# A change to a kernel

A Trainium2 kernel in Tile. Each change is traced through the code before it is run; then its result is given, and at the end why.

## The inputs

From the reference program:

~~~python
D_MODEL = 1024
BATCH = 1
SEQ = 1024
DEPTH = 2
CTX_LEN = 256
GRID_W = 64
N_MIXERS = 3
EPS = 1e-6
D_FF = 4 * D_MODEL
ATTN_HEADS = 8
ATTN_HD = D_MODEL // ATTN_HEADS // 2
ATTN_VD = 2 * ATTN_HD
QK_COLS = ATTN_HEADS * 2 * ATTN_HD
V_COLS = ATTN_HEADS * ATTN_VD
Q_BLOCK = 128
ROPE_BASE = 10000.0
S5_GROUP = 16
S5_GROUPS = D_MODEL // S5_GROUP
S5_STATE = 64
S5_CHUNK = 128
LRU_BW = 256
LRU_WIDTH = ((4 * D_MODEL // 3 + LRU_BW - 1) // LRU_BW) * LRU_BW
LRU_BLOCKS = LRU_WIDTH // LRU_BW
LRU_C = 8.0
CONV_W = 4
CONV_LEFT = 2
kernel_name = "hybrid_diffattn_s5_rglru_ctxprefix"
~~~

The reference program's inputs, by name, type and shape:

~~~text
x: float32 [1, 1024, 1024]
c: float32 [1, 1024]
ctx: float32 [1, 256, 1024]
c_ctx: float32 [1024]
ada_w: float32 [2, 1024, 6144]
ada_b: float32 [2, 6144]
norm_g: float32 [2, 4, 1024]
mlp_w1: float32 [2, 1024, 4096]
mlp_w2: float32 [2, 4096, 1024]
attn_w_qkv: float32 [1, 1024, 3072]
attn_w_o: float32 [1, 1024, 1024]
attn_lambda: float32 [1, 4, 64]
attn_subln: float32 [1, 128]
s5_a_re: float32 [1, 2, 64, 64]
s5_a_im: float32 [1, 2, 64, 64]
s5_b_re: float32 [1, 2, 64, 64, 16]
s5_b_im: float32 [1, 2, 64, 64, 16]
s5_c_re: float32 [1, 2, 64, 16, 64]
s5_c_im: float32 [1, 2, 64, 16, 64]
s5_log_dt: float32 [1, 2, 64]
s5_d: float32 [1, 1024]
s5_w_glu: float32 [1, 1024, 2048]
lru_w_in: float32 [0, 1024, 3072]
lru_conv_w: float32 [0, 4, 1536]
lru_conv_b: float32 [0, 1536]
lru_w_gate: float32 [0, 2, 2, 6, 256, 256]
lru_b_gate: float32 [0, 2, 2, 1536]
lru_a_param: float32 [0, 2, 1536]
lru_w_out: float32 [0, 1536, 1024]
~~~

## The kernel

This version passes the check below. Parts that the changes do not touch are left out, as marked.

~~~python
import numpy as np
import concourse.bass as bass
import concourse.tile as tile
from concourse import mybir
F32 = mybir.dt.float32
F32R = mybir.dt.float32r
I32 = mybir.dt.int32
AF = mybir.ActivationFunctionType
ALU = mybir.AluOpType
AX = mybir.AxisListType
KB = 256
EPS = 1e-6
# ... lines 13 to 52 left out
class Prog:
    def __init__(self, tc, I, out, dbg=None, stop=None):
        self.tc, self.nc, self.I, self.out = tc, tc.nc, I, out
# ... lines 56 to 72 left out
    def bank(self, i, n=512):
        return self.PS[:, i * 512 : i * 512 + n]
# ... lines 75 to 81 left out
    def drain(self):
        while self.bg:
            self.step()
    def stages(self, fns, gap=None):
        at = max([self.epi_at] + [at + len(f) for at, f in self.epi]) if gap is None else self.epi_at
# ... lines 87 to 109 left out
    def rms(self, src, junk):
        st = self.stat.next()
        self.nc.scalar.activation(junk, src, AF.Square, scale=1.0 / 32, accum_out=st[:, 0:1])
# ... lines 113 to 116 left out
        nc, I = self.nc, self.I
# ... lines 118 to 266 left out
    def to_feature(self, tiles, A, B, hi, lo, banks, tmps, k, eng=None, act=False, whole=False):
        nc = self.nc
        b = banks.next()
        n = 128 * len(tiles)
        for i, t in enumerate(tiles):
# ... lines 272 to 286 left out
    def v_norm(self, xs):
        tiles = []
        for x in xs:
            for sl in range(2):
                r = self.rms(x[:, sl], self.f0(4.5, 1024))
                self.nc.gpsimd.tensor_scalar(x[:, sl], x[:, sl], r, 1.0, ALU.mult, ALU.mult)
                tiles.append(x[:, sl])
        return tiles
    def phase_v(self):
        nc, I = self.nc, self.I
# ... lines 297 to 299 left out
        banks = [Ring([self.bank(i) for i in b]) for b in ((4, 6), (4, 6, 7), (4, 6, 7))]
        proj = Ring([self.bank(i) for i in range(4)])
# ... lines 302 to 314 left out
        def feature(g, k, eng=None):
            m = 1 if g == 2 else 0
            self.to_feature(tiles[g], A[:, m], B[:, m], self.hT[g][0], self.hT[g][1], banks[g], tmps[g], k, eng, k % 2 == 1)
# ... lines 318 to 328 left out
        tiles = [self.v_norm(self.x0)]
        acc = self.bank(5)
        for q in range(4):
            for seg, bank, ws in zip((1, 0), (5, 7), self.quarter0 if q == 0 else [None] * 2):
                self.ada_quarter(ws or self.ada_quarter_load(0, seg, q), 0, seg, q, self.bank(bank))
# ... lines 334 to 342 left out
        tiles.append(self.v_norm(self.x_load(1)))
# ... lines 344 to 348 left out
        tiles.append(self.v_norm(self.x_load(2)))
# ... lines 350 to 365 left out
                if nb and n == 1:
                    queries = self.b_start()
                if nb and n:
                    next(queries, None)
                self.step(6 if nb and n else 7)
        self.drain()
        for _ in queries:
            pass
    def proj_weights(self, h, T):
        wq = self.I["attn_w_qkv"][0].rearrange("(k p) n -> p k n", p=128)
        raw = shaped(self.raw.next(), (8, 128))
        self.dma(raw, wq[:, :, 1024 * T + 128 * h : 1024 * T + 128 * h + 128])
        wt = []
        def split(half):
            hi, lo = self.wr.next()
            self.split(hi, lo, raw[:, 4 * half : 4 * half + 4], self.nc.gpsimd)
            wt.extend((hi[:, j], lo[:, j]) for j in range(4))
            return wt
        return split
    def proj_group(self, h, T, g, wt, bank=None):
        nc = self.nc
        n, c0 = self.G_TOK[g], (256, 768, 0)[g]
        b = (self.qb.next() if bank is None else bank)[:, 0:n]
        scale = 1.0 if T else -0.125
        t = slice(c0 - 256, c0 + 256)
        hT = self.hT[g]
        q, sw, qc, s = self.rq, self.rs, self.rc, self.stg[:, :, 0:n]
        def product(k):
            return lambda: self.mm3(b, wt[k][0], wt[k][1], hT[0][:, k], hT[1][:, k], k == 0, k == 7)
        def out():
            dst = self.Kd if T else self.Qd
            self.dma(dst[h % 2, :, :, c0 : c0 + n].rearrange("l p n -> p l n"), s.bitcast(F32))
        def direct():
            nc.scalar.activation(s[:, 0], b, AF.Copy, scale=scale)
            nc.vector.scalar_tensor_tensor(s[:, 1], b, scale, s[:, 0].bitcast(F32), ALU.mult, ALU.subtract)
            out()
        def evac():
            nc.scalar.activation(q, b, AF.Copy, scale=scale)
            nc.vector.scalar_tensor_tensor(qc, b, scale, self.cosT[:, t], ALU.mult, ALU.mult)
            for j in range(4):
                self.dma(sw[32 * j : 32 * j + 32], q[32 * (j ^ 1) : 32 * (j ^ 1) + 32])
        def sine():
            nc.gpsimd.tensor_tensor(sw, sw, self.sinT[:, t], ALU.mult)
        def add():
            nc.vector.tensor_tensor(qc, qc, sw, ALU.add)
        def store():
            self.split(s[:, 0], s[:, 1], qc)
            out()
        return [product(k) for k in range(8)], [direct] if g == 2 else [evac, None, sine, add, store]
    def lam_setup(self):
        nc, I = self.nc, self.I
        t, pr = self.fv(0, 256), self.fv(1, 2, 64)
        self.dma(t, I["attn_lambda"].rearrange("o a b -> o (a b)").to_broadcast((128, 256)))
        t4 = shaped(t, (2, 2, 64))
        nc.vector.tensor_tensor(pr, t4[:, :, 0], t4[:, :, 1], ALU.mult)
        st = self.lamc = self.cst.tile([128, 12], F32, name="lamc")
        nc.vector.tensor_reduce(st[:, 0:2], pr, AX.X, ALU.add)
        nc.scalar.activation(st[:, 2:4], st[:, 0:2], AF.Exp)
        nc.scalar.activation(st[:, 4:6], st[:, 2:4], AF.Ln)
        nc.vector.tensor_tensor(st[:, 4:6], st[:, 0:2], st[:, 4:6], ALU.subtract)
        nc.vector.tensor_scalar(st[:, 4:6], st[:, 4:6], 1.0, None, ALU.add)
        nc.vector.tensor_tensor(st[:, 2:4], st[:, 2:4], st[:, 4:6], ALU.mult)
        nc.vector.tensor_tensor(st[:, 6:7], st[:, 3:4], st[:, 2:3], ALU.subtract)
        nc.vector.tensor_scalar(st[:, 6:7], st[:, 6:7], -0.2, None, ALU.add)
        self.neglam = st[:, 6:7]
        self.dma(st[:, 7:8], I["attn_subln"].rearrange("o e -> e o"))
        nc.vector.tensor_scalar(st[:, 7:8], st[:, 7:8], 0.8, None, ALU.mult)
        self.sg = st[:, 7:8]
        self.ones = st[:, 8:9]
        nc.vector.memset(self.ones, 1.0)
    TERMS = ((0, 0), (0, 1), (1, 0))
    def scores(self, u, Q, K):
        mm = self.nc.tensor.matmul
        def tiles(qs, *parts):
            for n, (i, j) in enumerate(self.TERMS):
                for c, k0, k1, o in parts:
                    rows = slice(64 * c, 64 * c + 64)
                    mm(self.PS[:, o : o + k1 - k0], Q[rows, i, qs], K[j][rows, k0:k1], start=n == 0, stop=n == 2)
        if u == 0:
            for t in range(2):
                tiles(slice(128 * t, 128 * t + 128), (0, 0, 256, 512 * t), (1, 0, 256, 1024 + 512 * t))
            return
# ... lines 448 to 454 stand in the diff
        ts = self.nc.vector.tensor_scalar
        if u == 0:
            for t in range(2):
                for c in range(2):
                    i = 512 * t + 1024 * c
                    ts(p[c][:, 256 * t : 256 * t + 256], self.PS[:, i : i + 256], 1.0, None, ALU.mult, ALU.min,
                       accum_out=sm[:, 2 * t + c : 2 * t + c + 1])
        else:
            for c in range(2):
                ts(p[c], self.PS[:, 1280 * c : 1280 * c + 1280], 1.0, None, ALU.mult, ALU.min, accum_out=sm[:, c : c + 1])
    def exps(self, u, c, p, sm, s0, sn):
        nc = self.nc
        if u == 0:
            for t in range(2):
                x = p[c][:, 256 * t : 256 * t + 256]
                nc.scalar.activation(x, x, AF.Exp, bias=sm[:, 2 * t + c : 2 * t + c + 1], scale=-1.0,
                                     accum_out=(sn if c else s0)[:, t : t + 1])
        else:
            nc.scalar.activation(p[c], p[c], AF.Exp, bias=sm[:, c : c + 1], scale=-1.0,
                                 accum_out=sn[:, 0:1] if c else s0[:, u + 1 : u + 2])
    def combine(self, u, p, s0, sn):
        v = self.nc.vector
        for t in range(2 if u == 0 else 1):
            q = t if u == 0 else u + 1
            v.reciprocal(sn[:, 2:3], sn[:, t : t + 1])
            v.scalar_tensor_tensor(sn[:, 3:4], s0[:, q : q + 1], sn[:, 2:3], self.neglam, ALU.mult, ALU.mult)
            k = slice(256 * t, 256 * t + 256) if u == 0 else slice(0, 1280)
            v.scalar_tensor_tensor(p[0][:, k], p[1][:, k], sn[:, 3:4], p[0][:, k], ALU.mult, ALU.add)
    def w_part(self, u, w, n, tb):
        if u == 0:
            for kt in range(2):
                for t in range(2):
                    self.nc.tensor.transpose(tb[:, 256 * kt + 128 * t : 256 * kt + 128 * t + 128],
                                             w[:, 256 * t + 128 * kt : 256 * t + 128 * kt + 128], self.ident)
            return shaped(tb, (2, 256)), self.wT[0][:, 0:2], self.wT[1][:, 0:2]
        k0, k1 = ((0, 4), (4, 6), (6, 10))[n]
        for kt in range(k0, k1):
            self.nc.tensor.transpose(tb[:, 128 * (kt - k0) : 128 * (kt - k0) + 128],
                                     w[:, 128 * kt : 128 * kt + 128], self.ident)
        qs = slice(128 * ((u - 1) % 2), 128 * ((u - 1) % 2) + 128)
        return shaped(tb[:, 0 : 128 * (k1 - k0)], (k1 - k0, 128)), self.wT[0][:, k0:k1, qs], self.wT[1][:, k0:k1, qs]
    def w_evac(self, tb, hi, lo, direct):
        nc = self.nc
        if direct:
            nc.scalar.activation(hi, tb, AF.Copy)
            nc.vector.tensor_tensor(lo, tb, hi.bitcast(F32), ALU.subtract)
        else:
            m, n = tb.shape[1:]
            t = shaped(self.wraw.next()[:, 0 : m * n], (m, n))
            nc.scalar.activation(t, tb, AF.Copy)
            nc.gpsimd.tensor_scalar(hi, t, 1.0, 0.0, ALU.mult, ALU.add)
            nc.gpsimd.tensor_tensor(lo, t, hi.bitcast(F32), ALU.subtract)
    def manual(self):
        nc = self.nc
        return self.tc.manual_schedule(engines={nc.tensor.engine, nc.vector.engine, nc.scalar.engine, nc.gpsimd.engine})
    AHEAD = {0: ((1, 2), (1, 0)), 2: ((1, 1),), 3: ((0, 2),), 5: ((0, 0),), 7: ((0, 1),)}
    def b_start(self):
        self.rq, self.rs, self.rc = self.fv(0, 512), self.fv(2, 512), self.fv(4, 512)
        self.cosT, self.sinT = self.wv(8, 1024), self.wv(12, 1024)
        self.raw = Ring([self.wv(0, 1024), self.wv(4, 1024)])
        self.wr = Ring([(self.rv(4 * i, 4, 128), self.rv(4 * i + 2, 4, 128)) for i in range(3)])
        self.stg = self.rv(12, 2, 512)
        self.qb = Ring([self.bank(i) for i in (4, 5)])
        splits = [self.proj_weights(0, 1), self.proj_weights(0, 0)]
        self.dma(self.cosT, self.I["cos_t"])
        self.dma(self.sinT, self.I["sin_t"])
        post = []
        for split, T in zip(splits, (1, 0)):
            split(0)
            wt = split(1)
            for g in (2, 0, 1):
                products, rest = self.proj_group(0, T, g, wt)
                for f in products:
                    f()
                for f in post:
                    f()
                rest[0]()
                post = rest[2:]
                yield
        for f in post:
            f()
    def phase_b(self):
        nc, mm = self.nc, self.nc.tensor.matmul
        p0 = Ring([self.view(self.F1, 5 * i, (1280,)) for i in range(2)])
        p1 = self.view(self.F1, 10, (1280,))
        self.wraw = Ring([self.view(self.F1, 15 + 2 * i, (512,)) for i in range(3)])
        o = self.fv(6, 256)
        sq = self.adat
        self.raw = Ring([self.wv(0, 1024)])
        Kr = Ring([self.view(self.R1, 5 * i, (1280,)) for i in range(4)])
        Vr = Ring([self.rv(36 + 5 * i, 10, 128) for i in range(3)] + [self.view(self.R1, 20, (10, 128))])
        Qr = Ring([self.rv(51 + 2 * i, 2, 256) for i in range(2)])
        self.wT = self.rv(16, 10, 256), self.rv(26, 10, 256)
        pb = self.bank(6)
        loaded = {}
        def load_k(h, c):
            K = loaded[h, "k", c] = Kr.next()
            for k0, k1 in ((0, 256), (256, 1280)):
                self.dma(K[:, k0:k1].bitcast(F32), self.Kd[h % 2, c, :, k0:k1])
# ... lines 554 to 562 left out
        def values(h, pair):
            V = loaded[h, "v"]
            last = 2 if pair == 0 else 10
            for kt in range(last):
                self.mm3(pb[:, 0:256], V[0][:, kt], V[1][:, kt], self.wT[0][:, kt], self.wT[1][:, kt],
                         kt == 0, kt == last - 1)
        hst = self.fv(7, 3, 8, 10)
        def pair_out(h, pair):
            d = o7[pair % 2] if h == 7 else o
            nc.scalar.activation(d, pb[:, 0:256], AF.Copy)
# ... lines 573 to 575 left out
        def pair_sums(h, pair):
            for i in range(2):
                mm(pb[:, 256 + i : 257 + i], sq[:, 128 * i : 128 * i + 128], self.ones, start=True, stop=True)
            nc.scalar.activation(hst[:, 1, h, 2 * pair : 2 * pair + 2], pb[:, 256:258], AF.Copy)
# ... lines 580 to 587 left out
        def norm_rows(h):
            nc.tensor.transpose(pb[0:10, 384:512], hst[:, 2, h], self.ident)
            rT = nrb[0:10, 0:128]
            nc.scalar.activation(rT, pb[0:10, 384:512], AF.Copy)
# ... lines 592 to 617 left out
        def norm7(pair):
            b = pb[:, 256:512]
# ... lines 620 to 642 left out
        def beside7(u):
# ... lines 644 to 648 left out
            for g, k0, k1 in {0: ((2, 0, 6),), 1: ((0, 0, 3),), 2: ((0, 3, 6),), 3: ((1, 0, 3),), 4: ((1, 3, 6),)}.get(u, ()):
                c0 = (256, 768, 0)[g]
                for j in range(2):
                    self.dma(self.oT[g][j][:, k0:k1].bitcast(F32),
                             self.on[k0:k1, j, :, c0 : c0 + self.G_TOK[g]].rearrange("k p n -> p k n"))
        def wo_group(i):
            g = 2 if i > 7 else i // 4
            c0 = 128 * (i - self.G_TILES[g][0])
            b = self.bank(i - 6 if 6 < i < 8 else 7)
            def product(k):
                hh, hl = (t[:, k, c0 : c0 + 128] for t in self.oT[g])
                return lambda: self.mm3(b, hh, hl, wt6[k][0], wt6[k][1], k == 0, k == 5)
            def out():
                wsum = wsums.next()
                nc.scalar.activation(wsum, b, AF.Copy)
                self.dma(self.wod[i], wsum)
            return [product(k) for k in range(6)], [out]
        wo_order = [8, 9] + list(range(8))
        self.qb = Ring([self.bank(7)])
        load_k(0, 0)
        load_k(0, 1)
        load_q(0, 0)
        load_q(0, 1)
        load_v(0)
        units = [(h, u) for h in range(8) for u in range(9)]
        prev, todo, sums, post, tail, run7 = None, [], [], [], [], []
        split = self.proj_weights(1, 1)
        split(0)
        wts = {1: split(1)}
        def next_post():
            f = post.pop(0) if post else None
            if f:
                f()
        ready = []
        def evac():
            while ready:
                self.w_evac(*ready.pop(0))
        with self.manual():
            for n in range(72 + 5):
                h, u = units[n] if n < 72 else (8, 9)
                front = n < 72
                groups = []
                pv = todo.pop(0)[1:] if todo and todo[0][0] == n else None
                late = pv and pv[1]
                parts = 3 if prev and prev[1] else 1 if prev else 0
                if front and n - 6 >= 9 and (n - 6) % 9 < 5 and (n - 6) // 9 < 7:
                    for x in {0: (0, 1), 4: ()}.get((n - 6) % 9, ((n - 6) % 9 + 1,)):
                        norm_load((n - 6) // 9 - 1, x)
                if h == 7 and u > 5:
                    load6(u)
                if front:
                    K = loaded[h, 'k', 0], loaded[h, 'k', 1]
                    pair = (u + 1) // 2
                    Q = loaded[h, pair]
                    s0 = hst[:, 0, h]
                    p, sn, sm = (p0.next(), p1), self.stat.next(), self.stat.next()
                    if u == 5 and h < 7:
                        load_v(h + 1)
                        load_k(h + 1, 0)
                    if u == 6 and h < 7:
                        load_k(h + 1, 1)
                    if u % 2 == 0 and u < 8 and (h, pair + 1) not in loaded:
                        load_q(h, pair + 1)
                    if h < 7:
                        groups = [self.proj_group(h + 1, *a, wts[a[0]], self.bank(4) if u == 0 and i == 0 else None)
                                  for i, a in enumerate(self.AHEAD.get(u, ()))]
                    if len(groups) == 2:
                        for f in groups[0][0] + groups[0][1]:
                            f()
                    self.scores(u, Q, K)
                    if u == 8 and h < 7:
                        load_q(h + 1, 0)
                        load_q(h + 1, 1)
                    self.maxima(u, p, sm)
                if front:
                    if h < 7:
                        if u == 0:
                            qsplit = self.proj_weights(h + 1, 0)
                        if u == 5 and h < 6:
                            ksplit = self.proj_weights(h + 2, 1)
                if 65 <= n < 75:
                    groups = [wo_group(wo_order[n - 65])]
                fills = [[], [], []]
                if h >= 7 and groups:
                    fills = [groups[0][0][i : i + 2] for i in (0, 2, 4)]
                elif groups:
                    fills = [groups[-1][0][i:j] for i, j in (((0, 4), (4, 8), (8, 8)) if u == 3 else ((0, 3), (3, 6), (6, 8)))]
                if h < 7 and u in (2, 5, 7):
                    for f in fills[0]:
                        f()
                    fills = fills[1:] + [[]]
                if pv:
                    values(*pv)
                for part in range(3):
                    if part < parts:
                        tb = pb[:, 256:512] if part == 1 else self.bank(7 if part == 2 and not groups else 5)
                        t = self.w_part(prev[1], prev[2], part, tb)
                        ready.append((*t, part == 0))
                    if not late or part == 2:
                        evac()
                    if part == 1:
                        next_post()
                    if front and part < 2:
                        self.exps(u, part, p, sm, s0, sn)
                    if front and part == 1:
                        self.combine(u, p, s0, sn)
                    if late and part == 1:
                        evac()
                    if part == 0:
                        todo7, run7 = run7, []
                        for f in todo7:
                            f.pop(0)()
                            if f:
                                run7.append(f)
                    if part == (2 if n < 73 else 0):
                        while sums and sums[0][0] <= n:
                            sums.pop(0)[1]()
                    for f in fills[part]:
                        f()
                if pv:
                    pair_out(*pv)
                    sums.append((n + 1, lambda a=pv: pair_sums(*a)))
                    if pv[0] == 7:
                        tail.append((n + 1, pv[1]))
                next_post()
                if groups:
                    rest = groups[-1][1]
                    rest[0]()
                    post += rest[1:]
                if h < 7 and u in (0, 2):
                    wts[0] = qsplit(u // 2)
                if h < 6 and u in (6, 7):
                    wk = ksplit(u - 6)
                if u == 8 and h < 6:
                    wts[1] = wk
                if front and u % 2 == 0:
                    todo.append((n + 2, h, pair))
                prev = (h, u, p[0]) if front else None
                if 0 < h < 8:
                    if u == 3:
                        newton = norm_calc(h - 1)
                    elif u == 4:
                        newton()
                    elif u == 5:
                        norm_rows(h - 1)
                if h < 8 and n - 6 >= 9 and (n - 6) % 9 < 5 and (n - 6) // 9 < 7:
                    norm_pair((n - 6) // 9 - 1, (n - 6) % 9)
                if n == 72:
                    self.raw = Ring([self.wv(8, 1024), self.wv(12, 1024)])
                    self.wo_raws = [self.wo_load(3, 0), self.wo_load(0, 1)]
                if n == 60:
                    wload6(0)
                if n == 62:
                    wload6(1)
                    wload6(2)
                    wsplit6(0)
                if h == 7:
                    beside7(u)
                    if u > 5:
                        norm6(u)
                if tail and tail[0][0] == n:
                    run7.append(list(norm7(tail.pop(0)[1])))
    def exp_exact(self, out, x, tmp, bits):
        v = self.nc.vector
        v.tensor_scalar(out, x, -87.0, 88.0, ALU.max, ALU.min)
        v.tensor_scalar(tmp, out, float(1.0 / np.log(2.0)), MAGIC, ALU.mult, ALU.add)
        v.tensor_scalar(tmp, tmp, -MAGIC, None, ALU.add)
        for c in LN2:
            v.scalar_tensor_tensor(out, tmp, -c, out, ALU.mult, ALU.add)
        v.tensor_scalar(tmp, tmp, 127.0, float(2.0**23), ALU.add, ALU.mult)
        v.tensor_copy(bits.bitcast(I32), tmp)
        v.tensor_scalar(tmp, out, 1.0 / 40320, 1.0 / 5040, ALU.mult, ALU.add)
        for f in (720, 120, 24, 6, 2, 1, 1):
            v.tensor_tensor(tmp, tmp, out, ALU.mult)
            v.tensor_scalar(tmp, tmp, 1.0 / f, None, ALU.add)
        v.tensor_tensor(out, tmp, bits, ALU.mult)
    def wrap(self, x, tmp):
        v = self.nc.vector
        v.tensor_scalar(tmp, x, float(1.0 / TWO_PI), MAGIC, ALU.mult, ALU.add)
# ... lines 828 to 831 left out
    def s5_prep(self):
        nc, I = self.nc, self.I
        v = nc.vector
        tt, ts = v.tensor_tensor, v.tensor_scalar
        fv = self.f0
        sm = Ring([fv( 0.25 * i, 64) for i in range(18)])
        flat = lambda n: I[n][0].rearrange("d g p -> (d g) p")
        ar, ai, ld = sm.next(), sm.next(), sm.next()
# ... lines 840 to 842 left out
        t0, t1, t2, t3 = sm.next(), sm.next(), sm.next(), sm.next()
# ... lines 844 to 846 left out
        zr, zi, e1, e8 = sm.next(), sm.next(), sm.next(), sm.next()
        ts(zr, ar, dt, None, ALU.mult)
        ts(zi, ai, dt, None, ALU.mult)
        self.exp_exact(e1, zr, t0, t1)
        ts(zr, zr, 8.0, None, ALU.mult)
# ... lines 852 to 854 left out
        sn, cs = sm.next(), sm.next()
        ts(t0, zi, 0.25, None, ALU.mult)
        tt(t1, t0, t0, ALU.mult)
        for out, cf in ((sn, (1 / 362880, -1 / 5040, 1 / 120, -1 / 6, 1.0)), (cs, (1 / 40320, -1 / 720, 1 / 24, -0.5, 1.0))):
            ts(out, t1, cf[0], cf[1], ALU.mult, ALU.add)
            for c in cf[2:]:
                tt(out, out, t1, ALU.mult)
                ts(out, out, c, None, ALU.add)
        tt(sn, sn, t0, ALU.mult)
        for _ in range(2):
            tt(t0, sn, sn, ALU.mult)
            tt(sn, sn, cs, ALU.mult)
            ts(sn, sn, 2.0, None, ALU.mult)
            ts(cs, t0, -2.0, 1.0, ALU.mult, ALU.add)
        ts(zi, zi, 8.0, None, ALU.mult)
        self.wrap(zi, t0)
        lr, li = sm.next(), sm.next()
        tt(lr, e1, cs, ALU.mult)
        tt(li, e1, sn, ALU.mult)
        den, cr, ci = sm.next(), sm.next(), sm.next()
# ... lines 875 to 878 left out
        ts(t1, lr, -1.0, None, ALU.add)
# ... lines 880 to 896 left out
        for h in range(2):
# ... lines 898 to 900 left out
            ts(shaped(pc[rows, :], (32, 2)), z, PHASE, None, ALU.mult)
# ... lines 902 to 914 left out
        def rotate():
            for c in (slice(0, 8), slice(8, 16)):
                ts(tmp, r1[:, c, 1], -1.0, None, ALU.mult)
# ... lines 918 to 922 left out
        ts(r1[:, :, 0], r1[:, :, 0], -1.0, None, ALU.mult)
        ts(r1[:, :, 1], r1[:, :, 1], -1.0, None, ALU.mult)
# ... lines 925 to 931 left out
        ta, tb = fv(24.5, 64, 16), fv(28.5, 64, 16)
# ... lines 933 to 938 left out
        tt(tb, bi, cib, ALU.mult)
        tt(half(0), ta, tb, ALU.subtract)
        yield
        tt(ta, bi, crb, ALU.mult)
        tt(tb, br, cib, ALU.mult)
        tt(half(1), ta, tb, ALU.add)
# ... lines 945 to 956 left out
        for m in (1, 2, 4):
# ... lines 958 to 960 left out
            ta, tb = fv(36.5, m, 2, 64), fv(38.5, m, 2, 64)
            tt(ta, pr[:, src], fr, ALU.mult)
            tt(tb, pi[:, src], fi, ALU.mult)
            tt(pr[:, dst], ta, tb, ALU.subtract)
            tt(ta, pr[:, src], fi, ALU.mult)
            tt(tb, pi[:, src], fr, ALU.mult)
            tt(pi[:, dst], ta, tb, ALU.add)
# ... lines 968 to 989 left out
        nc, I = self.nc, self.I
# ... lines 991 to 1092 left out
    def phase_c(self):
        nc, I = self.nc, self.I
# ... lines 1095 to 1101 left out
        yb = Ring([self.bank(i) for i in range(4)])
        tb = Ring([self.bank(5), self.bank(6)])
        order = (2, 0, 1)
        def finish(g, i, y):
# ... lines 1106 to 1108 left out
            def s0():
                self.tile_dma(x0, i, x)
                st = self.stat.next()
                nc.scalar.activation(b, y, AF.Square, scale=1.0 / 32, accum_out=st[:, 1:2])
                nc.scalar.activation(b, a, AF.Square, scale=1.0 / 32, accum_out=st[:, 0:1])
# ... lines 1114 to 1126 left out
        def feature(g, k, tmps=tmps):
            m = 1 if g == 2 else 0
            return self.to_feature([t[i] for i in self.G_TILES[g]], A[:, m], B[:, m], self.hT[g][0], self.hT[g][1],
                                   tb, tmps, k, nc.vector if g == 1 and k % 2 else None, k % 2 == 1)
# ... lines 1131 to 1135 left out
        for nb in range(2):
# ... lines 1137 to 1144 left out
            for g in order:
                for i in self.G_TILES[g]:
# ... lines 1147 to 1149 left out
                    k0 = 0 if nb else 6
                    for k in range(k0, 8):
                        self.mm3(y, hh[:, k], hl[:, k], wt[k][0], wt[k][1], k == k0, k == 7)
# ... lines 1153 to 1238 left out
    def pair_products(self, w, B, mb, tmps, emit):
# ... lines 1240 to 1242 left out
        sums = {"S4": ("S2", 0, 1), "S3": ("S1", 1, 1), "A12": ("A11", 0, 0)}
        alone = "P1" in w
        for n, x, bank in self.PRODUCTS:
            b = banks[bank]
# ... lines 1247 to 1290 left out
    def mlp0_head(self):
        B = self.B = self.blocks()
        raw, ring = Ring([self.wv(8 + 2 * i, 512) for i in range(4)]), Ring([self.rv(48 + 4 * i, 2, 512) for i in range(4)])
        mb = Ring([self.bank(i) for i in (4, 7, 0, 1, 2, 3)])
# ... lines 1295 to 1308 left out
    def mlp0_up(self):
# ... lines 1310 to 1312 left out
        acc, mb = self.bank(3), Ring([self.bank(i) for i in (0, 1, 2, 4, 5, 6, 7)])
# ... lines 1314 to 1330 left out
        self.drain()
    def mlp0_start(self):
# ... lines 1333 to 1341 left out
        self.yb = Ring([self.PS[:, x : x + 1024] for x in (2048, 3072, 0)])
        self.bg = [self.s5_phases(40), self.s5_tables(40, 0, self.bank(3), self.bank(2))]
# ... lines 1344 to 1365 left out
    def mlp0_down(self):
# ... lines 1367 to 1371 left out
        self.drain()
# ... lines 1373 to 1415 left out
    def m0_tile(self, i):
# ... lines 1417 to 1419 left out
        y, junk = self.yacc[i], self.PS[:, 1024:2048]
# ... lines 1421 to 1423 left out
        def squares(z, o, row, eng):
            nc.scalar.activation(junk, z, AF.Square, scale=1.0 / 32, accum_out=ms)
# ... lines 1426 to 1428 left out
        def first(z=y, eng=pool):
            if eng is v and i < 7:
                v.tensor_tensor(w, z, G, ALU.mult)
                nc.scalar.activation(junk, z, AF.Square, scale=1.0 / 32, accum_out=ms)
# ... lines 1433 to 1451 left out
    def rms2(self, src, eps=EPS):
        nc = self.nc
        st = self.stat.next()
        for h in range(2):
            nc.scalar.activation(self.bank(3), src[:, 512 * h : 512 * h + 512], AF.Square, scale=1.0 / 32,
                                 accum_out=st[:, h : h + 1])
# ... lines 1458 to 1460 left out
    def s5(self):
# ... lines 1462 to 1467 left out
        r = self.PS[:, 1536:1856]
# ... lines 1469 to 1472 left out
        ts = [[(self.fv(x, 2, 2, 160), self.fv((12.5, 20)[d], 2, 2, 160)) for x in ((5, 29.5), (15, 17.5))[d]] for d in range(2)]
# ... lines 1474 to 1504 left out
        xbank = [self.PS[:, 848 * d : 848 * d + 688] for d in range(2)]
# ... lines 1506 to 1515 left out
        def rotate(n, d, js=(0, 1)):
            Ps, Pc = phs[(2 * n + d) % 3]
            b = xbank[d]
            for j in js:
                t = ts[d][n % 2][j]
# ... lines 1521 to 1526 left out
        def scan(n, d, cs=(0, 1)):
            for c in cs:
                t1, t2 = (t[:, c].rearrange("p x n -> p (x n)") for t in ts[d][n % 2])
                v.tensor_tensor_scan(t2, r, t1, 0.0, ALU.mult, ALU.add)
        def back(eng, n, d, j):
# ... lines 1532 to 1536 left out
            t2 = ts[d][n % 2][1][:, :, :, h]
            eng.tensor_tensor(o, t2, Ps[:, :, :, h] if j else bcast(Pc[:, :, h], 1, 2), ALU.mult)
        def ybank(n, *dims):
            return bass.AP(self.PS.tensor, self.PS.offset + 2048 + 1024 * (n % 2), [list(self.PS.ap[0]), [256, 4]] + [list(d) for d in dims])
        def ypart(n, i):
            x = 2048 + 1024 * (n % 2) + 256 * i
            return self.PS[:, x : x + 128]
        def accum(n, i=0):
            x = 2176 + 1024 * (n % 2) + 256 * i
            return self.PS[:, x : x + 128]
        def yout(n, i):
            return self.PS[:, 512 * i : 512 * i + 128] if n == 15 else ypart(n, i)
# ... lines 1549 to 1569 left out
        def gelu_half(h):
# ... lines 1571 to 1573 left out
            y = lambda *dims: bass.AP(self.PS.tensor, self.PS.offset + 64 * h, [list(self.PS.ap[0]), [512, 4]] + [list(d) for d in dims])
# ... lines 1575 to 1580 left out
        def tr(kb, g, n=0):
            for i in range(4):
                o = self.PS[:, 512 * i + 128 + 128 * g : 512 * i + 256 + 128 * g] if kb == 7 else ypart(n, i)
                nc.tensor.transpose(o, ggs[kb % 2][:, 4 * g + i].rearrange("p g c -> p (g c)"), self.ident)
        def tr_out(kb, g, n=0):
            b = ybank(n, (1, 128))
            if kb == 7:
                b = bass.AP(self.PS.tensor, self.PS.offset + 128 + 128 * g, [list(self.PS.ap[0]), [512, 4], [1, 128]])
# ... lines 1589 to 1591 left out
        tiles = {i: self.m0_tile(i) for i in range(4, 8)}
        for i in range(4, 8):
            tiles[i][0]()
# ... lines 1595 to 1599 left out
        with self.manual():
            part = lambda i, *ks: [tiles[i][k]() for k in ks]
# ... lines 1602 to 1605 left out
            tiles[4][1](y, v)
            act.activation(U[:, :, 160:192], U[:, :, 0:32], AF.Copy)
            turn(0)
            part(4, ROOT)
            phase(0, 0)
            part(4, RES, SECOND, ROOT)
# ... lines 1612 to 1614 left out
            tiles[5][1](y, v)
            part(5, ROOT)
            self.transposed(1, 2)
            self.transposed(1, 3)
            part(4, MOD)
            part(5, RES, SECOND, ROOT)
            phase(0, 1)
            part(5, MOD)
            y = self.mlp0_last(6)
            tiles[6][1](y, v)
            part(6, ROOT)
            turn(2)
            part(6, RES, SECOND, ROOT)
            y = self.mlp0_last(7)
            part(6, MOD)
            tiles[7][1](y, v)
            part(7, ROOT, RES, SECOND)
            trig(0, 0)
            part(7, ROOT, MOD)
# ... lines 1634 to 1642 left out
            for n in range(17):
# ... lines 1644 to 1661 left out
                if run:
                    rotate(n, 0, (1,))
                    t1, t2 = ts[0][n % 2]
# ... lines 1665 to 1679 left out
                if run:
                    rotate(n, 1)
                    t1, t2 = ts[1][n % 2]
# ... lines 1683 to 1770 left out
    def glu_first(self, t, b):
        tk = slice(128 * t, 128 * t + 128)
        hh, hl = self.gT[0]
        for k in range(4):
            _, hi, lo = self.gluw[k // 2]
            self.mm3(self.bank(b), hh[:, k, tk], hl[:, k, tk], hi[:, k % 2], lo[:, k % 2], k == 0, False)
    def glu(self):
        nc, I = self.nc, self.I
# ... lines 1779 to 1781 left out
        for _ in self.rows_out(1, self.bank(3)):
# ... lines 1783 to 1785 left out
        yb = Ring([self.bank(i) for i in (0, 1, 2, 4)])
        self.raw = Ring([self.wv(x, 1024) for x in (12, 8, 4, 0)])
        self.hT = self.gT
        spare = [self.hv(64 + 4 * i, 1024).bitcast(F32) for i in range(4)]
        for g in range(2):
            for nb in range(4):
# ... lines 1792 to 1801 left out
                tiles = range(4 * g, 4 * g + 4)
                bs = dict(zip(tiles, (self.bank(b) for b in (7, 4, 5, 6)))) if first else {t: yb.next() for t in tiles}
                hh, hl = self.gT[g]
                tk = lambda t: slice(128 * (t % 4), 128 * (t % 4) + 128)
                for t in tiles:
# ... lines 1807 to 1814 left out
            if g == 0:
                self.glu_done(0, y1, G, spare, tmps, Ring([self.bank(6), self.bank(7)]))
        self.advance()
        self.glu_done(1, y1, G, [self.fv(36, 1024)] + spare[1:], tmps, Ring([self.bank(3)]))
    def glu_done(self, g, y1, G, xs, tmps, tb):
# ... lines 1820 to 1835 left out
        tiles = range(4 * g, 4 * g + 4)
        for t, x in zip(tiles, xs):
            finish(t, x)
        feature = lambda k, tmps: self.to_feature([y1[t] for t in tiles], A, B, *self.hT[g], tb, tmps, k,
# ... lines 1840 to 1844 left out
    RUNS = ((0, True), (1, True), (0, False), (1, False), (0, False), (1, True), (0, False))
    ALONE = 8
    def mlp1_up(self):
# ... lines 1848 to 1852 left out
        mb = Ring([self.bank(i) for i in banks])
# ... lines 1854 to 1912 left out
    def mlp1_start(self):
        free = self.banks1[:4]
        self.sets = [[self.bank(i) for i in x] for x in (free, [i for i in range(8) if i not in free])]
# ... lines 1916 to 1940 left out
    def mlp1_prep(self, s):
# ... lines 1942 to 1944 left out
        if s >= 4:
            k1, k3 = (k[fp] for k in self.K)
            if n == 1:
                tt(k1, b, k1, ALU.subtract)
            elif n in (2, 6):
                tt(k1, k3, k1, ALU.subtract)
            elif n == 4:
                tt(k3, k3, b, ALU.subtract)
            b = k3 if n in (3, 4, 5) else k1
        self.ops[s] = self.halves(a, self.slots.next()), self.halves(b, self.slots.next())
    def mlp1_down(self):
# ... lines 1956 to 1963 left out
        def products(s, t):
            n, fp = divmod(s, 16)
            a, w = self.ops[s]
            bank, new = self.RUNS[n]
            tk = slice(128 * t, 128 * t + 128)
            self.mm3(self.sets[bank][t], a[:, 0, tk], a[:, 1, tk], w[:, 0], w[:, 1], new and fp == 0, fp == 15,
# ... lines 1970 to 1998 left out
    def mlp1_done(self, t, y, b, late=None):
# ... lines 2000 to 2004 left out
        act.activation(junk[t % 4], y[:, hs[1]], AF.Square, scale=1.0 / 32, accum_out=st[:, 1:2])
# ... lines 2006 to 2009 left out
        act.activation(junk[t % 4], first, AF.Square, scale=1.0 / 32, accum_out=st[:, 0:1])
# ... lines 2011 to 2023 left out
    def run(self):
        tc = self.tc
        pool = lambda name, **kw: tc.tile_pool(name=name, bufs=1, **kw)
        with pool("cst") as self.cst, pool("psp", space=bass.MemoryType.PSUM) as psp, \
             pool("drp", space=bass.MemoryType.DRAM) as drp, pool("hp") as hp:
            dt = lambda name, *shape: drp.tile(list(shape), F32, name=name)
            self.PS = psp.tile([128, 4096], F32, name="PS")
# ... lines 2031 to 2049 left out
            self.misc = Ring([self.bank(i) for i in range(6, 8)])
# ... lines 2051 to 2100 left out
            with pool("k1") as k1, pool("k3") as k3, pool("f5") as fp, pool("r5") as rp:
                self.K1, self.K3 = k1.tile([128, 32 * KB], F32, name="K1"), k3.tile([128, 32 * KB], F32, name="K3")
# ... lines 2103 to 2133 left out
~~~

## The check

Each version is built for the chip and then run in the instruction-level simulator with its race detector on. The run must end, and the outputs must be finite and agree with the reference within bounds. A version can fail by a data race, a semaphore race, a deadlock, NaN or inf, wrong values, a read of memory that it has not written, or a refusal by the build. The simulator fills memory that was never written with NaN and refuses most reads of bytes that still belong to an earlier tile. Tile gives a tile its slot at its first write; tiles of one tag take their slots in the order in which the code first writes them, while other ready work may be reordered; a deadlock over slots is found when the kernel is built. The race detector takes semaphore waits and drains, with what follows from them, as order. Queue order serves between TensorE's matmuls and transposes, except in the row-tile case below; on another engine it does not order a compute instruction's write after an earlier compute instruction's read, whatever the distance. It also counts as data races, when nothing orders them, two engines on one PSUM bank and 32-partition quadrant, reads included; two matmuls from different row tiles of one tiling mode into one bank and quadrant; and two Pool instructions in which different Q7 cores both read or both write the same 16 partitions, the cores being counted from each operand's start partition. A wait on an engine's compute instruction covers its earlier compute instructions. Most reads of SBUF or PSUM bytes last written under another tensor's name are refused, padding included.

## Change 1, to the kernel above

~~~diff
--- before.py
+++ after.py
@@ -448,7 +448,6 @@
         qs = slice(128 * ((u - 1) % 2), 128 * ((u - 1) % 2) + 128)
         part = lambda c, k0, k1: (c, k0, k1, 1280 * c + k0)
         tiles(qs, part(0, 1024, 1280), part(1, 256, 512))
-        self.nc.tensor.drain()
         tiles(qs, part(0, 0, 512), part(1, 768, 1280))
         tiles(qs, part(0, 512, 1024), part(1, 512, 768), part(1, 0, 256))
     def maxima(self, u, p, sm):
~~~

### Trace

1. The diff has one hunk, in `scores`, in the branch for u >= 1. It deletes `self.nc.tensor.drain()` between the first `tiles(...)` call and the second. No operand, shape, index, tag or buffer changes. The memory concerned is `self.PS` columns 0 to 2560, that is banks 0 to 4 (512 fp32 columns each), all written by TensorE. The only thing removed is an order between earlier and later TensorE instructions.

2. Row tiles first. `rows = slice(64 * c, 64 * c + 64)` selects the contraction rows of `Q[rows, i, qs]` and `K[j][rows, k0:k1]`. With c = 0 the operands start at partition 0, with c = 1 at partition 64. Each matmul has 64 contraction rows and 128 output columns (`qs` is 128 wide). So c = 0 and c = 1 are two different row tiles of one tiling mode. Every output covers all 128 PSUM partitions, so all four quadrants.

3. Output columns come from `part = lambda c, k0, k1: (c, k0, k1, 1280 * c + k0)`.
   - Call 1: `part(0, 1024, 1280)` gives 1024 to 1280, bank 2, columns 0 to 256, row tile 0. `part(1, 256, 512)` gives 1536 to 1792, bank 3, row tile 1.
   - Call 2: `part(0, 0, 512)` is bank 0, row tile 0. `part(1, 768, 1280)` is 2048 to 2560, bank 4, row tile 1.
   - Call 3: `part(0, 512, 1024)` is bank 1, row tile 0. `part(1, 512, 768)` is 1792 to 2048, bank 3, row tile 1. `part(1, 0, 256)` is 1280 to 1536, bank 2, columns 256 to 512, row tile 1.

4. Banks 0 and 1 are written by row tile 0 only, and banks 3 and 4 by row tile 1 only; queue order serves within one row tile. Bank 2 is written by row tile 0 in call 1 and by row tile 1 in call 3. The columns are disjoint, but the Trainium skill's PSUM page says different row tiles may not access one bank at the same time and that software must keep them apart.

5. Is there enough between them? The order issued is: call 1, three terms of two matmuls, the last bank 2 write being the fifth; call 2, six matmuls; call 3, term 0, bank 1, bank 3, then bank 2 from row tile 1. Eight further matmuls stand between the two bank 2 writes. Distance is not an order under the check: queue order between TensorE's matmuls fails for different row tiles of one tiling mode in one bank and quadrant. The tensor engine page's finding that matmuls finish in program order does not replace this, since the check names this pair as a race.

6. Could a semaphore wait close it? Such a wait would have to sit on TensorE between call 1 and call 3's bank 2 write, and would have to cover call 1 of this unit. The reader of bank 2 is `self.maxima(u, p, sm)`, issued after the whole of `scores`. Waits that calls 2 or 3 carry for banks 0, 1 and 4 concern earlier readers: the previous unit's `ts(p[c], ...)`, or for bank 4 an earlier projection's `evac` or `direct`. Those followed older matmuls, so they say nothing about this unit's call 1. Nothing closes it here.

7. Could a full-array instruction stand between? `products`, `values` and `w_part` use 128 rows, but all are issued before or after `scores`, none inside. The schedule block `self.manual()` lists the tensor engine.

8. Does Tile put in a wait by itself? By the facts of Tile, two TensorE instructions on one bank get queue order only, and row tiles are the named exception. The drain was the line that covered it.

9. Other places. For u = 0 the offsets are `512 * t` and `1024 + 512 * t`: banks 0, 1 for c = 0 and 2, 3 for c = 1, no shared bank. From one unit to the next, row tile 0's bank 2 write follows the DVE read of bank 2, which followed row tile 1's write, so that crossing is ordered. Accumulation: the `start` of call 3 clears bank 2's bits, but call 1's group has had its last term issued, so values hold in issue order.

10. Repetition: units u = 1, a middle u = 4 and u = 8 run the same branch for each of 8 heads; the first meeting is at h = 0, u = 1.

11. Weighing: the unordered pair in bank 2, row tile 0 against row tile 1, rests on program text and occurs on every schedule. No deadlock, space or legality change was found. The forecast is a data race on PSUM bank 2 in the first u = 1 unit.

Verdict before the run: it fails with a data race (chance of passing: 4 in 100).

### Result

The version failed with a data race.

~~~text
PsumBankConflict: PSUM bank conflict (core 0): PE WRITE(PS_66) and the earlier PE WRITE(PS_66) both use PSUM bank 2, partitions 0-31, and nothing orders them: the earlier instruction is PE instruction #1095 and engine PE is only synchronized with PE instructions through #1066. PSUM collision: two Tensor Engine matmuls from different row tiles (stationary operands at SBUF partitions 0 and 64, tiling mode 64x128) write the same PSUM bank quadrant (partitions 0-127 and 0-127) without ordering. The PE array runs different row tiles of one tiling mode concurrently; on trn2 this is NRT error 1004 (PSUM_COLLISION) at 4 or more fp32 columns per matmul and silently wrong sums at 1-2 columns.
Prior Instruction I-1940 :  PE Matmult out=[dt.float32@PS_66_set+1024:[[4096, 128], [1, 256]]] in=[dt.float32r@R1_1833_set+1024:[[6400, 64], [1, 256]], dt.float32r@R0_107_set+13824:[[15104, 64], [1, 128]]] start_tensor_calc=False stop_tensor_calc=True tile_size=(64, 128) tile_position=(0, 0) 
Current Instruction I-1950 :  PE Matmult out=[dt.float32@PS_66_set+1280:[[4096, 128], [1, 256]]] in=[dt.float32r@R1_1833_set+409600:[[6400, 64], [1, 256]], dt.float32r@R0_107_set+980224:[[15104, 64], [1, 128]]] start_tensor_calc=True stop_tensor_calc=False tile_size=(64, 128) tile_position=(64, 0) 
~~~

## Why change 1 failed

Another version passed the same check. Against the failing version:

~~~diff
--- before.py
+++ after.py
@@ -446,10 +446,8 @@
                 tiles(slice(128 * t, 128 * t + 128), (0, 0, 256, 512 * t), (1, 0, 256, 1024 + 512 * t))
             return
         qs = slice(128 * ((u - 1) % 2), 128 * ((u - 1) % 2) + 128)
-        part = lambda c, k0, k1: (c, k0, k1, 1280 * c + k0)
-        tiles(qs, part(0, 1024, 1280), part(1, 256, 512))
-        tiles(qs, part(0, 0, 512), part(1, 768, 1280))
-        tiles(qs, part(0, 512, 1024), part(1, 512, 768), part(1, 0, 256))
+        for k0, k1 in ((1024, 1280), (0, 512), (512, 1024)):
+            tiles(qs, *((c, k0, k1, 1536 * c + k0) for c in range(2)))
     def maxima(self, u, p, sm):
         ts = self.nc.vector.tensor_scalar
         if u == 0:
@@ -460,7 +458,7 @@
                        accum_out=sm[:, 2 * t + c : 2 * t + c + 1])
         else:
             for c in range(2):
-                ts(p[c], self.PS[:, 1280 * c : 1280 * c + 1280], 1.0, None, ALU.mult, ALU.min, accum_out=sm[:, c : c + 1])
+                ts(p[c], self.PS[:, 1536 * c : 1536 * c + 1280], 1.0, None, ALU.mult, ALU.min, accum_out=sm[:, c : c + 1])
     def exps(self, u, c, p, sm, s0, sn):
         nc = self.nc
         if u == 0:
@@ -732,7 +730,7 @@
                     fills = [groups[0][0][i : i + 2] for i in (0, 2, 4)]
                 elif groups:
                     fills = [groups[-1][0][i:j] for i, j in (((0, 4), (4, 8), (8, 8)) if u == 3 else ((0, 3), (3, 6), (6, 8)))]
-                if h < 7 and u in (2, 5, 7):
+                if h < 7 and u in (2, 3, 5, 7):
                     for f in fills[0]:
                         f()
                     fills = fills[1:] + [[]]
@@ -740,7 +738,8 @@
                     values(*pv)
                 for part in range(3):
                     if part < parts:
-                        tb = pb[:, 256:512] if part == 1 else self.bank(7 if part == 2 and not groups else 5)
+                        spare = (5, 6, 5) if u == 0 or not front else (0, 6, 1)
+                        tb = pb[:, 256:512] if part == 1 else self.bank(7 if part == 2 and not groups else spare[part])
                         t = self.w_part(prev[1], prev[2], part, tb)
                         ready.append((*t, part == 0))
                     if not late or part == 2:
~~~

For u >= 1 the failing `scores` writes PSUM bank 2 from both row tiles. `part(0, 1024, 1280)` covers columns 1024 to 1280 from rows 0 to 63. `part(1, 0, 256)` covers 1280 to 1536 from rows 64 to 127. Bank 2 is columns 1024 to 1536.

The message names I-1940 at offset 1024, tile position (0, 0), closing its group, and I-1950 at offset 1280, tile position (64, 0), opening one. PE was synchronized only through #1066, and the earlier write is #1095. In the original kernel, `self.nc.tensor.drain()` stood between the two calls and ordered the pair.

The deciding rule is in the check and the message, and the PSUM page agrees: different row tiles may not access one bank at the same time, and software must synchronize them.

The repair's `1536 * c + k0` puts c = 0 in banks 0 to 2 and c = 1 in banks 3 to 5, so no bank is shared. `maxima` reads at `1536 * c`. Since scores for u >= 1 now take bank 5, `spare` moves the transposes issued beside those units off it. This cures the conflict.

Whether a chip would collide is unclear (not run). The PSUM page measured error 1004 for such pairs, but here nine matmuls lie between, and the tensor engine page reports matmuls ending in program order.

The trace in hindsight. Steps 3 to 6 decided it: bank 2 is written from both row tiles, and no wait lies between. Step 5 is false in "Eight further matmuls stand between the two bank 2 writes": the sixth matmul of call 1, six of call 2 and two of call 3 make nine, which fits I-1940 and I-1950. Its conclusion does not depend on the count. The result settles step 6's doubt about other waits, since PE was synchronized only through #1066. The operands fit step 10's first unit: R1 offset 1024 is the first K slot, and R0 offset 13824 is 13568 + 256, the low half of the second Q slot, with `qs` starting at 0.

To carry over. When a drain between TensorE matmuls is removed, list each matmul's row tile and output bank, and look for a bank that two row tiles write with no other wait between them, even where the columns are disjoint.
